# Two-layer sequence block: long-convolution mixer, pooling mixer and squared-ReLU MLPs

A Trainium2 kernel in Tile, and a series of changes to it. Each change is traced through the code, then its result is given.

A `Stream` loads weights on the sync queue into four `raw` tiles, and splits each into a float32r high part on ScalarE and a low part on VectorE, held in rings of weight tiles. TensorE multiplies these parts with the split activations in `xT`, `YT` or the `ft` tiles, accumulating three products per term in PSUM banks. The first phase runs 48 projection tiles, with hooks that compute the filter, its transforms and the convolution between them; the later phases run the output projection, the pooling mixer and two MLPs. At a layer boundary `unit_pass` runs the same pieces once per token half, and its slots hold transposes, residual adds and weight splits. `tc.manual_schedule()` keeps the written order on each engine, and the tracked accesses and tile slots order the engines against each other.

## The inputs

The reference program's inputs, by name, type and shape:

~~~text
x: float32 [1, 256, 2048]
norm_g: float32 [2, 4, 2048]
mix_w_in: float32 [1, 2048, 6144]
hy_short_w: float32 [1, 3, 3072]
hy_short_b: float32 [1, 3072]
hy_filt_w1: float32 [1, 33, 64]
hy_filt_b1: float32 [1, 64]
hy_filt_w2: float32 [1, 64, 64]
hy_filt_b2: float32 [1, 64]
hy_filt_w3: float32 [1, 64, 2048]
hy_filt_b3: float32 [1, 2048]
hy_freq: float32 [1, 64]
hy_bias: float32 [1, 1024]
sc_conv_w: float32 [1, 3, 1024]
mix_w_out: float32 [1, 2048, 2048]
pool_w: float32 [1, 4, 512, 512]
pool_scale: float32 [1, 2048]
mlp_w1: float32 [2, 2048, 8192]
mlp_w2: float32 [2, 8192, 2048]
~~~

## The kernel

This version passes the check below.

~~~python
import math
from contextlib import ExitStack
import numpy as np
import concourse.bass as bass
import concourse.tile as tile
from concourse import mybir
from concourse._compat import with_exitstack
from concourse.masks import make_identity
F32 = mybir.dt.float32
F32R = mybir.dt.float32r
AF = mybir.ActivationFunctionType
ALU = mybir.AluOpType
PSUM = bass.MemoryType.PSUM
AX = mybir.AxisListType
P = 128
L = 256
D = 2048
KT = D // P
DFF = 4 * D
DH = D // 2
EPS = 1e-6
POOL_WINDOWS = (2, 4, 8, 16)
EMB = 33
BANDW = 400
ZSEQ = []
for _q in range(4):
    for _c in (2 * _q, 2 * _q + 1):
        ZSEQ += [("x1", _c), ("v", _c)]
    ZSEQ += [("x0", 2 * _q), ("x0", 2 * _q + 1)]
    for _c in (2 * _q, 2 * _q + 1):
        ZSEQ += [("gc", _c), ("xv", _c), ("gb", _c)]
ZBASE = {"x0": 0, "x1": 8, "v": 16, "gb": 24, "gc": 32, "xv": 40}
O_G0A, O_G2A, O_G0B, O_G2B = 0, 16, 32, 48
O_HYW, O_HYB, O_SCW, O_INV = 64, 136, 160, 184
NPAR = 192
class Stream:
    RAW = 4
    def __init__(self, nc, raw_pool):
        self.nc, self.raw_pool = nc, raw_pool
        self.items = []
        self.raws = {}
        self.parts = {}
        self.n_dma = self.n_split = 0
        self.released = 0
        self.weight_no = 0
        self.rings = []
        self.ring_at = 0
        self.history = {}
        self.ahead = 4
        self.half = []
        self.held = False
    def add_ring(self, pool, tag, bufs):
        self.rings += [(pool, tag, bufs)] * bufs
        self.history[tag] = []
    def weight(self, ap):
        self.items.append(("w", ap, self.weight_no))
        self.weight_no += 1
        return self.weight_no - 1
    def raw(self, ap, fn):
        self.items.append(("r", ap, fn))
    def call(self, fn):
        self.items.append(("c", None, fn))
    def _dma(self):
        i = self.n_dma
        kind, ap, what = self.items[i]
        if kind == "c":
            what()
        else:
            t = self.raw_pool.tile([P, 1024], F32, tag="raw", name="raw")
            self.nc.sync.dma_start(out=t, in_=ap)
            self.raws[i] = t
        self.n_dma += 1
    def hi(self, upto):
        if self.n_split >= self.n_dma:
            return False
        i = self.n_split
        kind, ap, what = self.items[i]
        if kind == "w":
            if what > upto:
                return False
            pool, tag, bufs = self.rings[self.ring_at % len(self.rings)]
            old = self.history[tag]
            if len(old) >= bufs and old[-bufs] >= self.released:
                return False
            old.append(what)
            self.ring_at += 1
            hi = pool.tile([P, 1024], F32R, tag=tag + "h", name="whi", bufs=bufs)
            lo = pool.tile([P, 1024], F32R, tag=tag + "l", name="wlo", bufs=bufs)
            self.nc.scalar.copy(hi, self.raws[i])
            self.half.append((i, what, hi, lo))
        elif kind == "r":
            what(self.raws.pop(i))
        self.n_split += 1
        return True
    def lo(self):
        if not self.half:
            return False
        i, what, hi, lo = self.half.pop(0)
        self.nc.vector.tensor_tensor(lo, self.raws.pop(i), hi.bitcast(F32), ALU.subtract)
        self.parts[what] = (hi, lo)
        return True
    def load(self):
        moved = False
        while self.n_dma < len(self.items) and len(self.raws) < self.RAW:
            self._dma()
            moved = True
        return moved
    def pump(self, at):
        while True:
            moved = self.load()
            if not self.held or at not in self.parts:
                upto = at if self.held else at + self.ahead
                moved = self.hi(upto) or moved
                while self.half and (not self.held or self.half[0][1] <= at):
                    moved = self.lo()
            if not moved:
                return
    def get(self, n):
        if n not in self.parts:
            self.pump(n)
        return self.parts[n]
    def done(self, n):
        del self.parts[n]
        assert n == self.released
        self.released += 1
@with_exitstack
def trunk(ctx: ExitStack, tc: tile.TileContext, x, xT_d, win_d, wout_d, w1s_d, w1_d, w2_d, pw_d,
          par_d, gb_d, fw1_d, fp_d, fw2_d, fw3_d, fbias_d, embT_d, window_d, tk_d, t4_d, band_d, out):
    nc = tc.nc
    ctx.enter_context(tc.manual_schedule())
    common = ctx.enter_context(tc.tile_pool(name="common", bufs=1))
    ps = ctx.enter_context(tc.tile_pool(name="ps", bufs=6, space=PSUM))
    pst = ctx.enter_context(tc.tile_pool(name="pst", bufs=2, space=PSUM))
    S = Stream(nc, ctx.enter_context(tc.tile_pool(name="raw", bufs=Stream.RAW)))
    S.add_ring(ctx.enter_context(tc.tile_pool(name="sa", bufs=5)), "sa", 5)
    def bank():
        return ps.tile([P, 512], F32, tag="mm", name="mm")
    def tbank():
        return pst.tile([P, 512], F32, tag="tr", name="tr")
    mm = nc.tensor.matmul
    V, A = nc.vector, nc.scalar
    xT = common.tile([P, KT, 512], F32R, name="xT")
    ident = common.tile([P, P], F32, name="ident")
    par = common.tile([P, NPAR], F32, name="par")
    eps = common.tile([P, 1], F32, name="eps")
    st = common.tile([P, 48], F32, name="st")
    A.dma_start(out=par, in_=par_d)
    make_identity(nc, ident)
    V.memset(eps, EPS)
    A.copy(st[:, 46:47], eps)
    pre = {}
    def w_b(src):
        return [S.weight(src[:, h * 1024:(h + 1) * 1024]) for h in range(2)]
    def w_a(src, n):
        return [S.weight(src[:, h * 1024:(h + 1) * 1024]) for h in range(n)]
    def split_to(hi, lo, src, scale=None):
        if scale is None:
            A.copy(hi, src)
            V.tensor_tensor(lo, src, hi.bitcast(F32), ALU.subtract)
        else:
            A.activation(hi, src, AF.Copy, scale=scale)
            V.scalar_tensor_tensor(lo, src, scale, hi.bitcast(F32), ALU.mult, ALU.subtract)
    def b_tile(pieces, width):
        acc = bank()
        for h, n in enumerate(pieces):
            S.pump(n)
            hi, lo = S.get(n)
            for kk in range(8):
                k = 8 * h + kk
                a, b = hi[:, kk * P:(kk + 1) * P], lo[:, kk * P:(kk + 1) * P]
                if width == 512:
                    mm(acc, a, xT[:, k, :], start=k == 0, stop=False)
                else:
                    mm(acc[:, :256], a, xT[:, k, 0:256], start=k == 0, stop=False)
                    mm(acc[:, :256], a, xT[:, k, 256:512], start=False, stop=False)
                mm(acc[:, :256], b, xT[:, k, 0:256], start=False, stop=k == 15)
            S.done(n)
        return acc
    def a_piece(acc, t, src, k0, part, first, last):
        hi, lo = part
        for kk in range(2):
            sh = src(k0 + kk)[:, t * P:(t + 1) * P]
            sl = src(k0 + kk)[:, 256 + t * P:256 + (t + 1) * P]
            a, b = hi[:, kk * 512:(kk + 1) * 512], lo[:, kk * 512:(kk + 1) * 512]
            mm(acc, sh, a, start=first and kk == 0, stop=False)
            mm(acc, sh, b, start=False, stop=False)
            mm(acc, sl, a, start=False, stop=last and kk == 1)
    def a_chunk(pieces, src):
        accs = [bank(), bank()]
        for i, n in enumerate(pieces):
            S.pump(n)
            part = S.get(n)
            for t in range(2):
                a_piece(accs[t], t, src, 2 * i, part, i == 0, i == len(pieces) - 1)
            S.done(n)
        return accs
    right = ExitStack()
    yp = right.enter_context(tc.tile_pool(name="yt", bufs=1, side="right"))
    YT = yp.tile([P, KT, 512], F32R, name="YT")
    fft = ExitStack()
    fp = fft.enter_context(tc.tile_pool(name="fft", bufs=1))
    tk = fp.tile([P, 2, 4, 256], F32R, name="tk")
    t4 = fp.tile([P, 2, 4, 256], F32R, name="t4")
    h2T = fp.tile([EMB * 2 - 1, 256], F32, name="h2T")
    fw1 = fp.tile([EMB, 64], F32, name="fw1")
    fw2 = fp.tile([64, 64], F32, name="fw2")
    fpar = fp.tile([64, 3], F32, name="fpar")
    embT = fp.tile([EMB, 256], F32, name="embT")
    r_bc = fp.tile([P, 256], F32, name="r_bc")
    zpads = [fp.tile([P, 258], F32, name=f"zp{i}") for i in range(3)]
    for t_, d_ in ((embT, embT_d), (fw1, fw1_d), (fpar, fp_d), (fw2, fw2_d)):
        A.dma_start(out=t_, in_=d_)
    for z in zpads:
        V.memset(z[:, 0:258:257], 0.0)
    V.memset(h2T[64:65, :], 1.0)
    def take_xT(q):
        def fn(raw):
            for kk in range(4):
                k = 4 * q + kk
                split_to(xT[:, k, 0:256], xT[:, k, 256:512], raw[:, kk * 256:(kk + 1) * 256],
                         par[:, O_G0A + k:O_G0A + k + 1])
        return fn
    def take_x(i):
        def fn(raw):
            A.activation(raw, raw, AF.Square, accum_out=st[:, i:i + 1])
            if i == 3:
                for t in range(2):
                    rsqrt_of(st[:, 2 * t:2 * t + 2], t)
        return fn
    def take_table(dst, i):
        def fn(raw):
            A.copy(dst[:, i].rearrange("p a b -> p (a b)"), raw)
        return fn
    def rsqrt_of(parts, t):
        w = st[:, 16 + 8 * t:24 + 8 * t]
        r = st[:, 8 + 4 * t:9 + 4 * t]
        V.tensor_reduce(w[:, 0:1], parts, axis=AX.X, op=ALU.add)
        A.activation(w[:, 1:2], w[:, 0:1], AF.Sqrt, bias=eps, scale=1.0 / D)
        V.tensor_scalar(w[:, 2:3], w[:, 0:1], 1.0 / D, EPS, ALU.mult, ALU.add)
        V.reciprocal(w[:, 3:4], w[:, 1:2])
        V.scalar_tensor_tensor(w[:, 4:5], w[:, 3:4], w[:, 3:4], w[:, 2:3], ALU.mult, ALU.mult)
        V.tensor_scalar(w[:, 5:6], w[:, 4:5], -0.5, 1.5, ALU.mult, ALU.add)
        V.tensor_tensor(r, w[:, 3:4], w[:, 5:6], ALU.mult)
        return r
    windows = {}
    def load_window(q):
        def fn():
            w = fp.tile([P, 2, 512], F32, name="win")
            w3 = fp.tile([65, 512], F32, name="fw3")
            bias = fp.tile([1, 256], F32, name="fbias")
            nc.sync.dma_start(out=w, in_=window_d[q])
            nc.sync.dma_start(out=w3, in_=fw3_d[q])
            nc.sync.dma_start(out=bias, in_=fbias_d[:, q * 256:(q + 1) * 256])
            windows[q] = w, w3, bias
        return fn
    def xT_piece(q):
        S.raw(xT_d[:, q * 1024:(q + 1) * 1024], take_xT(q))
    zt = []
    first = win_d[0]
    xT_piece(0)
    zt.append([S.weight(first[:, 0:1024])])
    xT_piece(1)
    xT_piece(2)
    zt[0].append(S.weight(first[:, 1024:2048]))
    xT_piece(3)
    for i in range(4):
        zt.append(w_b(win_d[1 + i]))
        S.raw(x[i // 2][:, (i % 2) * 1024:(i % 2 + 1) * 1024], take_x(i))
    zt.append(w_b(win_d[5]))
    S.call(load_window(0))
    for i in range(2):
        zt.append(w_b(win_d[6 + i]))
        S.raw(tk_d[:, i * 1024:(i + 1) * 1024], take_table(tk, i))
    for i in range(2):
        zt.append(w_b(win_d[8 + i]))
        S.raw(t4_d[:, i * 1024:(i + 1) * 1024], take_table(t4, i))
    for f in range(10, 48):
        if f in (12, 22, 34):
            S.call(load_window({12: 1, 22: 2, 34: 3}[f]))
        zt.append(w_b(win_d[f]))
    wout = [w_a(wout_d[n], 8) for n in range(4)]
    mlp1, mlp2 = [], []
    poolw = None
    for l in range(2):
        m1 = []
        m2 = []
        if l == 1:
            poolw = [w_a(pw_d[g], 2) for g in range(4)]
        for g in range(4):
            if g == 0:
                m1.append(("skew", w_a(w1s_d[l], 8)))
                fs = range(4, 16)
            else:
                fs = range(16 * g, 16 * g + 16)
            for f in fs:
                m1.append(("b", w_b(w1_d[l, f - 4])))
            m2.append([w_a(w2_d[l, g, n], 8) for n in range(4)])
        mlp1.append(m1)
        mlp2.append(m2)
    def filter_layer(acc, bias, dst):
        a = fp.tile([64, 256], F32, tag="fa", name="fa", bufs=1)
        k_ = fp.tile([64, 256], F32, tag="fk", name="fk", bufs=1)
        V.tensor_scalar(a, acc, bias, fpar[:, 1:2], ALU.add, ALU.mult)
        V.tensor_scalar(k_, a, 1.0 / (2.0 * math.pi), 12582912.0, ALU.mult, ALU.add)
        V.tensor_scalar(k_, k_, 12582912.0, None, ALU.subtract)
        V.scalar_tensor_tensor(a, k_, -6.28125, a, ALU.mult, ALU.add)
        V.scalar_tensor_tensor(a, k_, -(2.0 * math.pi - 6.28125), a, ALU.mult, ALU.add)
        V.tensor_scalar(a, a, -3.1415925, 3.1415925, ALU.max, ALU.min)
        A.activation(dst, a, AF.Sin)
    h1T = fp.tile([64, 256], F32, name="h1T")
    def filter_1():
        acc = tbank()
        mm(acc[:64, :256], fw1, embT, start=True, stop=True)
        filter_layer(acc[:64, :256], fpar[:, 0:1], h1T)
    def filter_2():
        acc = tbank()
        mm(acc[:64, :256], fw2, h1T, start=True, stop=True)
        filter_layer(acc[:64, :256], fpar[:, 2:3], h2T[0:64, :])
        A.activation(st[:, 47:48], eps, AF.Sqrt)
    sds, kqs = {}, {}
    def filter_3(q):
        sd = fp.tile([P, 2, 2, 512], F32R, tag="sd", name="sd")
        win, w3, bias = windows.pop(q)
        for l in range(2):
            acc = tbank()
            for s in range(2):
                mm(acc[:, s * 256:(s + 1) * 256], h2T[:, l * P:(l + 1) * P],
                   w3[:, s * 256:(s + 1) * 256], start=True, stop=True)
            h = fp.tile([P, 512], F32, tag="t2", name="fh", bufs=3)
            V.tensor_tensor(h, acc, win[:, l], ALU.mult)
            if l == 0:
                V.tensor_tensor(h[0:1, 0:256], h[0:1, 0:256], bias, ALU.add)
                V.memset(h[0:1, 256:512], 0.0)
            c = fp.tile([P, 512], F32, tag="t2", name="fc", bufs=3)
            V.tensor_tensor(c[:, 0:256], h[:, 0:256], h[:, 256:512], ALU.add)
            V.tensor_tensor(c[:, 256:512], h[:, 0:256], h[:, 256:512], ALU.subtract)
            split_to(sd[:, l, 0], sd[:, l, 1], c)
        sds[q] = sd
    def dft(acc, f, tab, hi, lo):
        for part in range(2):
            o = acc[:, part * 256:(part + 1) * 256]
            n = 0
            for s in range(2):
                th = tab[:, s, 2 * part, f * P:(f + 1) * P]
                tl = tab[:, s, 2 * part + 1, f * P:(f + 1) * P]
                h_, l_ = hi(s, part), lo(s, part)
                for a, b in ((th, h_), (th, l_), (tl, h_)):
                    mm(o, a, b, start=n == 0, stop=n == 5)
                    n += 1
    def filter_4(q):
        sd = sds.pop(q)
        kq = fp.tile([P, 2, 768], F32, tag="kq", name="kq")
        for f in range(2):
            acc = tbank()
            dft(acc, f, tk, lambda s, p_: sd[:, s, 0, p_ * 256:(p_ + 1) * 256],
                lambda s, p_: sd[:, s, 1, p_ * 256:(p_ + 1) * 256])
            A.copy(kq[:, f, 0:512], acc)
            A.copy(kq[:, f, 512:768], acc[:, 0:256])
        kqs[q] = kq
    us, Us, Pq, x0s = {}, {}, {}, {}
    def to_tokens(c):
        q = c // 2
        if c % 2 == 0:
            Us[q] = (fp.tile([P, 2, 256], F32R, tag="uh", name="uh", bufs=2),
                     fp.tile([P, 2, 256], F32R, tag="ul", name="ul", bufs=2))
        u = us.pop(c)
        acc = tbank()
        for s in range(2):
            nc.tensor.transpose(acc[:, s * P:(s + 1) * P], u[:, s * P:(s + 1) * P], ident)
        at = slice((c % 2) * P, (c % 2) * P + P)
        src = acc[:, 0:256].rearrange("p (s c) -> p s c", s=2)
        split_to(Us[q][0][:, :, at], Us[q][1][:, :, at], src)
    def conv_forward(q):
        uh, ul = Us.pop(q)
        kq = kqs.pop(q)
        ph = fp.tile([P, 2, 512], F32R, tag="ph", name="ph")
        pl = fp.tile([P, 2, 512], F32R, tag="pl", name="pl")
        for f in range(2):
            acc = tbank()
            dft(acc, f, t4, lambda s, p_: uh[:, s, :], lambda s, p_: ul[:, s, :])
            a = fp.tile([P, 512], F32, tag="t2", name="pa", bufs=3)
            b = fp.tile([P, 512], F32, tag="t2", name="pb", bufs=3)
            o = fp.tile([P, 512], F32, tag="t2", name="po", bufs=3)
            V.tensor_tensor(a, acc, kq[:, f, 0:512], ALU.mult)
            V.tensor_tensor(b, acc, kq[:, f, 256:768], ALU.mult)
            V.tensor_tensor(o[:, 0:256], a[:, 0:256], a[:, 256:512], ALU.subtract)
            V.tensor_tensor(o[:, 256:512], b[:, 0:256], b[:, 256:512], ALU.add)
            split_to(ph[:, f], pl[:, f], o)
        Pq[q] = (ph, pl)
    def conv_inverse(q):
        ph, pl = Pq.pop(q)
        for cc in range(2):
            c = 2 * q + cc
            acc = tbank()
            o = acc[:, 0:256]
            n = 0
            for f in range(2):
                for part in range(2):
                    at = slice(part * 256 + cc * P, part * 256 + cc * P + P)
                    th, tl = t4[:, f, 2 * part], t4[:, f, 2 * part + 1]
                    for a, b in ((ph[:, f, at], th), (ph[:, f, at], tl), (pl[:, f, at], th)):
                        mm(o, a, b, start=n == 0, stop=n == 11)
                        n += 1
            y = fp.tile([P, 256], F32, tag="t1", name="y", bufs=3)
            V.tensor_tensor(y, o, x0s.pop(c), ALU.mult)
            split_to(YT[:, c, 0:256], YT[:, c, 256:512], y)
    n_pad = [0]
    x1s, gcs, ybs = {}, {}, {}
    def pad():
        n_pad[0] += 1
        return zpads[n_pad[0] % 3]
    def conv3(dst, z, w, bias):
        if bias is None:
            A.activation(dst, z[:, 1:257], AF.Copy, scale=w(1))
        else:
            A.activation(dst, z[:, 1:257], AF.Identity, bias=bias, scale=w(1))
        V.scalar_tensor_tensor(dst, z[:, 0:256], w(0), dst, ALU.mult, ALU.add)
        V.scalar_tensor_tensor(dst, z[:, 2:258], w(2), dst, ALU.mult, ALU.add)
    def t1(tag="t1", bufs=3):
        return fp.tile([P, 256], F32, tag=tag, name=tag, bufs=bufs)
    def after(kind, c, acc):
        z = acc[:, 0:256]
        if kind in ("x0", "x1", "v"):
            F = ZBASE[kind] + c
            zp = pad()
            V.tensor_tensor(zp[:, 1:257], z, r_bc, ALU.mult)
            d = t1("x0", 3) if kind == "x0" else t1("x1", 2) if kind == "x1" else t1()
            conv3(d, zp, lambda j: par[:, O_HYW + 3 * F + j:O_HYW + 3 * F + j + 1],
                  par[:, O_HYB + F:O_HYB + F + 1])
            if kind == "x0":
                x0s[c] = d
            elif kind == "x1":
                x1s[c] = d
            else:
                u = t1("u", 2)
                V.tensor_tensor(u, d, x1s.pop(c), ALU.mult)
                us[c] = u
        elif kind == "gc":
            g = t1("gc", 2)
            V.tensor_tensor(g, z, r_bc, ALU.mult)
            gcs[c] = g
        elif kind == "xv":
            w = t1()
            V.tensor_tensor(w, z, r_bc, ALU.mult)
            zp = pad()
            V.tensor_tensor(zp[:, 1:257], w, gcs.pop(c), ALU.mult)
            d = t1("yb", 2)
            conv3(d, zp, lambda j: par[:, O_SCW + 3 * c + j:O_SCW + 3 * c + j + 1], None)
            ybs[c] = d
        else:
            w = t1()
            V.tensor_tensor(w, z, r_bc, ALU.mult)
            y = t1()
            V.tensor_tensor(y, w, ybs.pop(c), ALU.mult)
            split_to(YT[:, 8 + c, 0:256], YT[:, 8 + c, 256:512], y)
    def spread_r():
        acc = tbank()
        for t in range(2):
            rb = fp.tile([P, P], F32, tag="rb", name="rb", bufs=2)
            V.tensor_scalar(rb, ident, 0.0, st[:, 8 + 4 * t:9 + 4 * t], ALU.mult, ALU.add)
            mm(acc[:, t * P:(t + 1) * P], rb, ident, start=True, stop=True)
        A.copy(r_bc, acc[:, 0:256])
    hooks = {}
    def at(step, fn, *a):
        hooks.setdefault(step, []).append((fn, a))
    at(6, filter_1)
    at(8, filter_2)
    for q in range(4):
        b = 12 * q
        first_step = 9 if q == 0 else b + 2
        at(first_step, filter_3, q)
        at(first_step + 2, filter_4, q)
        at(b + 5, to_tokens, 2 * q)
        at(b + 6, to_tokens, 2 * q + 1)
        at(max(first_step + 3, b + 7), conv_forward, q)
        at(max(first_step + 5, b + 9), conv_inverse, q)
    waiting = []
    for i, (kind, c) in enumerate(ZSEQ):
        acc = b_tile(zt[i], 256)
        if i == 4:
            spread_r()
        if i >= 4:
            for w in waiting:
                after(*w)
            waiting = []
        waiting.append((kind, c, acc))
        for fn, a in hooks.get(i, []):
            fn(*a)
    for w in waiting:
        after(*w)
    fft.close()
    late = ExitStack()
    lp = late.enter_context(tc.tile_pool(name="late", bufs=1))
    S.add_ring(late.enter_context(tc.tile_pool(name="sb", bufs=3)), "sb", 3)
    S.ahead = 7
    xt = lp.tile([P, 2, D], F32, name="xt")
    ac = lp.tile([P, 2, D], F32, name="ac")
    for t in range(2):
        nc.gpsimd.dma_start(out=xt[:, t], in_=x[t])
    def spread(row):
        g = lp.tile([P, D], F32, tag="g", name="g", bufs=2)
        nc.gpsimd.dma_start(out=g, in_=gb_d[row:row + 1, :].to_broadcast([P, D]))
        return g
    def ch(n):
        return slice(n * 512, (n + 1) * 512)
    def junk():
        return lp.tile([P, 512], F32, tag="w2", name="junk", bufs=2)
    def sums(t, n, src):
        A.activation(junk(), src, AF.Square, accum_out=st[:, 4 * t + n:4 * t + n + 1])
    def x_sums(t):
        for n in range(4):
            A.activation(junk(), xt[:, t, ch(n)], AF.Square, accum_out=st[:, 32 + 4 * t + n:33 + 4 * t + n])
    def m_rms(t):
        return rsqrt_of(st[:, 4 * t:4 * t + 4], t)
    def x_rms(t):
        rsqrt_of(st[:, 32 + 4 * t:36 + 4 * t], t)
    def inv_square(t):
        x_sums(t)
        w = st[:, 42 + 2 * t:44 + 2 * t]
        V.tensor_reduce(w[:, 0:1], st[:, 32 + 4 * t:36 + 4 * t], axis=AX.X, op=ALU.add)
        V.tensor_scalar(w[:, 1:2], w[:, 0:1], 1.0 / D, EPS, ALU.mult, ALU.add)
        V.reciprocal(st[:, 40 + t:41 + t], w[:, 1:2])
    def residual(t, n):
        V.scalar_tensor_tensor(xt[:, t, ch(n)], ac[:, t, ch(n)], st[:, 8 + 4 * t:9 + 4 * t], xt[:, t, ch(n)],
                               ALU.mult, ALU.add)
    def x_to_features(t, n, goff, by_scalar=False):
        accs = [bank(), bank()] if n % 2 else [tbank(), tbank()]
        part = [accs[kk % 2][:, (kk // 2) * P:(kk // 2 + 1) * P] for kk in range(4)]
        for kk in range(4):
            k = 4 * n + kk
            nc.tensor.transpose(part[kk], xt[:, t, k * P:(k + 1) * P], ident)
        if by_scalar:
            z = lp.tile([P, 4, P], F32, tag="w2", name="zf", bufs=2)
            for kk in range(4):
                k = 4 * n + kk
                A.activation(z[:, kk], part[kk], AF.Copy, scale=par[:, goff + k:goff + k + 1])
            split_to(xT[:, 4 * n:4 * n + 4, t * P:(t + 1) * P], xT[:, 4 * n:4 * n + 4, 256 + t * P:256 + (t + 1) * P], z)
            return
        for kk in range(4):
            k = 4 * n + kk
            split_to(xT[:, k, t * P:(t + 1) * P], xT[:, k, 256 + t * P:256 + (t + 1) * P], part[kk],
                     par[:, goff + k:goff + k + 1])
    def units_of(pieces):
        return [(n, 2 * i, 0, i == 0, i == len(pieces) - 1) for i, n in enumerate(pieces)]
    def unit_pass(units, t, src, post, slots, release):
        acc = None
        for u, (n, k0, ai, first_, last_) in enumerate(units):
            for f in slots.get(u, ()):
                f()
            S.pump(n)
            part = S.get(n)
            if first_:
                acc = bank()
            a_piece(acc, t, src, k0, part, first_, last_)
            if release:
                S.done(n)
                S.pump(n + 1)
            if last_:
                post(t, ai, acc)
        for f in slots.get("end", ()):
            f()
    def steps(*fs):
        return [lambda f=f: f[0](*f[1:]) for f in fs]
    def hi():
        S.load()
        S.hi(10 ** 9)
    def lo():
        S.lo()
        S.load()
    def boundary(units, src, post, uslots, switch, units2, src2, post2, vslots, wslots):
        unit_pass(units, 0, src, post, {"end": steps((m_rms, 0), *[(residual, 0, n) for n in range(4)])}, False)
        S.held = True
        unit_pass(units, 1, src, post, uslots, True)
        switch()
        unit_pass(units2, 0, src2, post2, vslots, False)
        S.held = "held" in wslots
        unit_pass(units2, 1, src2, post2, wslots, True)
    X, R, H_, L_ = x_to_features, residual, (hi,), (lo,)
    g1 = spread(0)
    def after_out(t, n, acc):
        V.tensor_tensor(ac[:, t, ch(n)], acc, g1[:, ch(n)], ALU.mult)
        sums(t, n, acc)
    ysrc = lambda k: YT[:, k]
    xsrc = lambda k: xT[:, k]
    for n in range(3):
        for t, acc in enumerate(a_chunk(wout[n], ysrc)):
            after_out(t, n, acc)
    class Mlp:
        def __init__(self, l, g3row):
            self.stack = ExitStack()
            self.pool = self.stack.enter_context(tc.tile_pool(name=f"ft{l}", bufs=4, side="right"))
            self.g3 = spread(g3row)
            self.todo = list(mlp1[l])
            self.w2 = mlp2[l]
            self.f0 = self.tile()
            self.first = units_of(self.todo.pop(0)[1])
            self.waiting = []
        def tile(self):
            return self.pool.tile([P, 4, 512], F32R, tag="ft", name="ft")
        def post_first(self, t, ai, acc):
            s = lp.tile([P, 512], F32, tag="w2", name="rl", bufs=2)
            A.activation(s, acc, AF.Relu)
            f = lp.tile([P, 512], F32, tag="w2f", name="ff", bufs=1)
            V.scalar_tensor_tensor(f, acc, 0.0, s, ALU.max, ALU.mult)
            self.waiting.append((t, f))
        def turn_first(self):
            for t, f in self.waiting:
                tr = tbank()
                for kk in range(4):
                    nc.tensor.transpose(tr[:, kk * P:(kk + 1) * P], f[:, kk * P:(kk + 1) * P], ident)
                split_to(self.f0[:, :, t * P:(t + 1) * P], self.f0[:, :, 256 + t * P:256 + (t + 1) * P],
                         tr.rearrange("p (a b) -> p a b", a=4))
            self.waiting = []
        def after_b(self, acc, dst):
            sb = lp.tile([P, 256], F32, tag="w1", name="sb", bufs=3)
            A.copy(sb, acc[:, 256:512])
            z = lp.tile([P, 256], F32, tag="w1", name="z", bufs=3)
            V.tensor_tensor(z, acc[:, 0:256], sb, ALU.add)
            f = lp.tile([P, 256], F32, tag="w1", name="f", bufs=3)
            V.scalar_tensor_tensor(f, z, 0.0, z, ALU.max, ALU.mult)
            split_to(dst[:, 0:256], dst[:, 256:512], f)
        def after_2(self, t, n, acc, g):
            r2 = st[:, 40 + t:41 + t]
            o = ac[:, t, ch(n)]
            if g == 0:
                A.activation(o, acc, AF.Copy, scale=r2)
            else:
                V.scalar_tensor_tensor(o, acc, r2, o, ALU.mult, ALU.add)
            if g == 3:
                sums(t, n, o)
                V.tensor_tensor(o, o, self.g3[:, ch(n)], ALU.mult)
        def run(self):
            for g in range(4):
                fts = [self.f0] if g == 0 else []
                pend = None
                for i in range(12 if g == 0 else 16):
                    if i % 4 == 0:
                        cur = self.tile()
                        fts.append(cur)
                    _, pieces = self.todo.pop(0)
                    acc = b_tile(pieces, 512)
                    if g == 0 and i == 0:
                        self.turn_first()
                        for t in range(2):
                            inv_square(t)
                    if pend is not None:
                        self.after_b(*pend)
                    pend = (acc, cur[:, i % 4])
                self.after_b(*pend)
                fsrc = lambda k, fts=fts: fts[k // 4][:, k % 4]
                for n in range(4):
                    if g == 3 and n == 3:
                        return units_of(self.w2[g][n]), fsrc
                    for t, acc in enumerate(a_chunk(self.w2[g][n], fsrc)):
                        self.after_2(t, n, acc, g)
        def post_last(self, t, ai, acc):
            self.after_2(t, 3, acc, 3)
    box = {}
    def to_mlp0():
        right.close()
        box["m"] = Mlp(0, 1)
    class Later:
        def __init__(self, f):
            self.f = f
        def __call__(self, *a):
            return self.f()(*a)
    def first_units(l):
        return units_of(mlp1[l][0][1])
    turn = Later(lambda: box["m"].turn_first)
    boundary(
        units_of(wout[3]), ysrc, lambda t, ai, acc: after_out(t, 3, acc),
        {2: steps(H_), 3: steps((X, 0, 0, O_G2A), H_, L_), 4: steps((X, 0, 1, O_G2A), H_, L_),
         5: steps((X, 0, 2, O_G2A), H_, L_), 6: steps((X, 0, 3, O_G2A), H_, L_), 7: steps(H_),
         "end": steps(H_, L_, (m_rms, 1), (R, 1, 0), (R, 1, 1), H_)},
        to_mlp0, first_units(0), xsrc, Later(lambda: box["m"].post_first),
        {0: steps((R, 1, 2), (R, 1, 3)), 1: steps(L_), 3: steps(L_), 4: steps(L_), 6: steps((X, 1, 0, O_G2A)),
         7: steps((X, 1, 1, O_G2A))},
        {1: steps((X, 1, 2, O_G2A)), 3: steps((X, 1, 3, O_G2A)), 5: [turn]})
    m0 = box["m"]
    units, fsrc = m0.run()
    bstack = ExitStack()
    Z = {}
    def to_pool():
        m0.stack.close()
        bp = bstack.enter_context(tc.tile_pool(name="bp", bufs=1, side="right"))
        box["bp"] = bp
        box["band"] = bp.tile([P, 4, BANDW], F32R, name="band")
        nc.gpsimd.dma_start(out=box["band"], in_=band_d)
        box["psb"] = spread(2)
        box["g1b"] = spread(3)
    def after_z(t, g, acc):
        bufs = 4 if t == 0 else 2
        zh = box["bp"].tile([P, 512], F32R, tag=f"zh{t}", name="zh", bufs=bufs)
        zl = box["bp"].tile([P, 512], F32R, tag=f"zl{t}", name="zl", bufs=bufs)
        split_to(zh, zl, acc, st[:, 8 + 4 * t:9 + 4 * t])
        Z[t, g] = (zh, zl)
    def pool_sums(t, g):
        acc = bank()
        n = 0
        for s in range(2):
            at = (0, 144, 128, 272)[2 * t + s]
            for z in Z[s, g]:
                mm(acc, box["band"][:, g, at:at + P], z, start=n == 0, stop=n == 3)
                n += 1
        o = ac[:, t, ch(g)]
        iv = O_INV + 4 * t + g
        V.scalar_tensor_tensor(o, acc, par[:, iv:iv + 1], box["psb"][:, ch(g)], ALU.mult, ALU.mult)
        sums(t, g, o)
    def pool_gain(t, g):
        o = ac[:, t, ch(g)]
        V.tensor_tensor(o, o, box["g1b"][:, ch(g)], ALU.mult)
    def pool_group(g):
        for t in range(2):
            pool_sums(t, g)
        for t in range(2):
            pool_gain(t, g)
    punits = []
    for g in range(4):
        for i, n in enumerate(poolw[g]):
            punits.append((n, 4 * g + 2 * i, g, i == 0, i == 1))
    boundary(
        units, fsrc, m0.post_last,
        {2: steps(H_), 3: steps((X, 0, 0, O_G0B), H_, L_), 4: steps((X, 0, 1, O_G0B), H_, L_),
         5: steps((X, 0, 2, O_G0B), H_, L_), 6: steps((X, 0, 3, O_G0B), L_), 7: steps((x_sums, 0)),
         "end": steps(H_, (m_rms, 1), (R, 1, 0), (R, 1, 1), (R, 1, 2), (R, 1, 3), L_, (x_rms, 0))},
        to_pool, punits, xsrc, after_z,
        {1: steps(H_, L_), 2: steps(H_, L_), 4: steps(H_, L_, (x_sums, 1)), 6: steps((X, 1, 0, O_G0B)),
         7: steps((X, 1, 1, O_G0B), (x_rms, 1))},
        {"held": (), 1: steps((X, 1, 2, O_G0B)), 3: steps((X, 1, 3, O_G0B)), 4: steps((pool_group, 0), H_),
         5: steps(L_), 6: steps((pool_group, 1), H_), 7: steps(L_), "end": steps((pool_group, 2), H_)})
    pool_sums(0, 3)
    pool_sums(1, 3)
    m_rms(0)
    R(0, 0)
    R(0, 1)
    X(0, 0, O_G2B, True)
    pool_gain(0, 3)
    R(0, 2)
    lo()
    X(0, 1, O_G2B, True)
    R(0, 3)
    hi()
    lo()
    bstack.close()
    m1 = Mlp(1, 4)
    unit_pass(
        m1.first, 0, xsrc, m1.post_first,
        {1: steps((X, 0, 2, O_G2B, True), H_, L_), 2: steps((m_rms, 1), (pool_gain, 1, 3)),
         3: steps((X, 0, 3, O_G2B, True), H_, L_), 4: steps(H_, L_, (R, 1, 0), (R, 1, 1)),
         5: steps(H_, L_, (R, 1, 2), (R, 1, 3)), 7: steps((X, 1, 0, O_G2B, True))}, False)
    S.held = False
    unit_pass(m1.first, 1, xsrc, m1.post_first,
              {1: steps((X, 1, 1, O_G2B, True)), 3: steps((X, 1, 2, O_G2B, True)), 5: steps((X, 1, 3, O_G2B, True)),
               6: steps((m1.turn_first,))}, True)
    units, fsrc = m1.run()
    def finish(t):
        m_rms(t)
        for n in range(4):
            residual(t, n)
            nc.sync.dma_start(out=out[t][:, ch(n)], in_=xt[:, t, ch(n)])
    unit_pass(units, 0, fsrc, m1.post_last, {"end": steps((finish, 0))}, False)
    unit_pass(units, 1, fsrc, m1.post_last, {"end": steps((finish, 1))}, True)
    m1.stack.close()
    late.close()
def _constants():
    f32 = np.float32
    t = np.linspace(0.0, 1.0, L, dtype=f32)[:, None]
    w_pos = (f32(2.0 * math.pi) * np.arange(L, dtype=f32)[:, None]) / f32(L)
    bands = np.linspace(1e-4, 15.0, 16, dtype=f32)[None, :]
    ang = (w_pos * bands).astype(f32).astype(np.float64)
    emb = np.concatenate([t, np.cos(ang), -np.sin(ang)], axis=-1).astype(f32)
    deltas = np.linspace(math.log(1e-2) / 1.5, math.log(1e-2) / 0.3, DH, dtype=f32)[None, :]
    window = np.exp((-t * np.abs(deltas)).astype(f32).astype(np.float64)).astype(f32)
    w = window.reshape(2, P, 4, 256).transpose(2, 1, 0, 3)
    window = np.concatenate([w, w], axis=-1)
    def parts(m):
        hi = m.astype(f32).view(np.uint32)
        hi = ((hi + np.uint32(0x7FF) + ((hi >> np.uint32(12)) & np.uint32(1))) & np.uint32(0xFFFFF000)).view(f32)
        return hi, (m - hi).astype(f32)
    def table(arg, scale):
        rows = [*parts(np.cos(arg) * scale), *parts(np.sin(arg) * scale)]
        a = np.stack(rows, axis=1)
        return np.ascontiguousarray(a.reshape(2, P, 4, 256).transpose(1, 0, 2, 3)).reshape(P, 2048)
    n = np.arange(256, dtype=np.float64)
    f = (2.0 * n + 1.0) * math.pi / 512.0
    tk = table(n[:, None] * f[None, :], 1.0 / 256.0)
    t4 = table((n[:, None] + 0.5) * f[None, :], 1.0)
    band = np.zeros((P, 4, BANDW), f32)
    inv = np.zeros((P, 2, 4), f32)
    pos = np.arange(L)
    for g, wd in enumerate(POOL_WINDOWS):
        r = wd // 2
        cnt = np.minimum(pos + r + 1, L) - np.maximum(pos - r, 0)
        full = (np.abs(pos[:, None] - pos[None, :]) <= r).astype(f32)
        full[pos, pos] -= cnt
        band[:, g, 0:144] = full[:P, 0:144]
        band[:, g, 256:400] = full[P:, 112:256]
        inv[:, :, g] = (f32(1.0) / cnt.astype(f32)).reshape(2, P).T
    return dict(embT=np.ascontiguousarray(emb.T), window=np.ascontiguousarray(window), tk=tk, t4=t4, band=band), inv
def _arrange(x, norm_g, mix_w_in, hy_short_w, hy_short_b, hy_filt_w1, hy_filt_b1, hy_filt_w2, hy_filt_b2,
             hy_filt_w3, hy_filt_b3, hy_freq, hy_bias, sc_conv_w, mix_w_out, pool_w, pool_scale, mlp_w1, mlp_w2):
    c = np.ascontiguousarray
    consts, inv = _constants()
    chan = lambda v: v.reshape(-1, P).T
    def features(w):
        return c(w.reshape(KT, P, -1, P).transpose(2, 1, 0, 3)).reshape(-1, P, KT * P)
    def tokens(w, kt):
        return c(w.reshape(kt, P, -1, 512).transpose(2, 1, 0, 3)).reshape(-1, P, kt * 512)
    order = [ZBASE[kind] + i for kind, i in ZSEQ]
    win = features(mix_w_in[0])[order]
    par = np.concatenate(
        [chan(norm_g[0, 0]), chan(norm_g[0, 2]), chan(norm_g[1, 0]), chan(norm_g[1, 2]),
         hy_short_w[0].reshape(3, 24, P).transpose(2, 1, 0).reshape(P, 72), chan(hy_short_b[0]),
         sc_conv_w[0].reshape(3, 8, P).transpose(2, 1, 0).reshape(P, 24), inv.reshape(P, 8)], axis=1)
    return dict(
        x=c(x.reshape(2, P, D)),
        xT=c(x[0].T.reshape(KT, P, L).transpose(1, 0, 2)).reshape(P, KT * L),
        win=win,
        wout=tokens(mix_w_out[0], KT),
        w1s=np.stack([tokens(mlp_w1[l][:, :512], KT)[0] for l in range(2)]),
        w1=np.stack([features(mlp_w1[l][:, 512:]) for l in range(2)]),
        w2=np.stack([np.stack([tokens(mlp_w2[l, g * 2048:(g + 1) * 2048], KT) for g in range(4)]) for l in range(2)]),
        pw=np.stack([tokens(pool_w[0, g], 4)[0] for g in range(4)]),
        par=c(par),
        gb=c(np.stack([norm_g[0, 1], norm_g[0, 3], pool_scale[0], norm_g[1, 1], norm_g[1, 3]])),
        fw1=c(hy_filt_w1[0]),
        fp=c(np.stack([hy_filt_b1[0], hy_freq[0], hy_filt_b2[0]], axis=1)),
        fw2=c(hy_filt_w2[0]),
        fw3=c(np.concatenate([hy_filt_w3[0], hy_filt_b3[0][None]], axis=0)
              .reshape(65, 2, 4, 256).transpose(2, 0, 1, 3)).reshape(4, 65, 512),
        fbias=c(hy_bias[0][None]),
        **consts,
    )
_ORDER = ["x", "xT", "win", "wout", "w1s", "w1", "w2", "pw", "par", "gb", "fw1", "fp", "fw2", "fw3", "fbias",
          "embT", "window", "tk", "t4", "band"]
def kernel(**inputs):
    import concourse.bacc as bacc
    from concourse.bass_utils import run_bass_kernel_spmd
    arrays = {f"in_{k}": v for k, v in _arrange(**{k: np.asarray(v) for k, v in inputs.items()}).items()}
    nc = bacc.Bacc("TRN2", target_bir_lowering=False, num_devices=1)
    args = []
    for name in _ORDER:
        a = arrays[f"in_{name}"]
        args.append(nc.dram_tensor(f"in_{name}", a.shape, mybir.dt.from_np(a.dtype), kind="ExternalInput").ap())
    out = nc.dram_tensor("out_0", (2, P, D), F32, kind="ExternalOutput").ap()
    with tile.TileContext(nc) as tc:
        trunk(tc, *args, out)
    r = run_bass_kernel_spmd(nc, [arrays], core_ids=[0])
    return r.results[0]["out_0"].reshape(1, L, D)
~~~

## The check

Each version is built for the chip and then run in the instruction-level simulator with its race detector on. The run must end, and the outputs must be finite and agree with the reference within bounds. A version can fail by a data race (a PSUM bank conflict among them), a semaphore race, a deadlock, NaN or inf, wrong values, a read of memory that it has not written, or a refusal by the build. The simulator fills memory that was never written with NaN and refuses most reads of bytes that still belong to an earlier tile. Tile gives a tile its slot at its first write; tiles of one tag take their slots in the order in which the code first writes them, while other ready work may be reordered; a deadlock over slots is found when the kernel is built.

## Change 1, to the kernel above

~~~diff
--- before.py
+++ after.py
@@ -667,15 +667,18 @@
     def first_units(l):
         return units_of(mlp1[l][0][1])
     turn = Later(lambda: box["m"].turn_first)
+    def XS(t, n, goff):
+        x_to_features(t, n, goff, True)
+    g = O_G2A
     boundary(
         units_of(wout[3]), ysrc, lambda t, ai, acc: after_out(t, 3, acc),
-        {2: steps(H_), 3: steps((X, 0, 0, O_G2A), H_, L_), 4: steps((X, 0, 1, O_G2A), H_, L_),
-         5: steps((X, 0, 2, O_G2A), H_, L_), 6: steps((X, 0, 3, O_G2A), H_, L_), 7: steps(H_),
-         "end": steps(H_, L_, (m_rms, 1), (R, 1, 0), (R, 1, 1), H_)},
+        {2: steps(H_), 3: steps((XS, 0, 0, g), L_), 4: steps((XS, 0, 1, g), H_), 5: steps((XS, 0, 2, g), L_, H_),
+         6: steps((XS, 0, 3, g)), 7: steps(H_),
+         "end": steps(L_, (m_rms, 1), (R, 1, 0), L_, (R, 1, 1), H_, L_)},
         to_mlp0, first_units(0), xsrc, Later(lambda: box["m"].post_first),
-        {0: steps((R, 1, 2), (R, 1, 3)), 1: steps(L_), 3: steps(L_), 4: steps(L_), 6: steps((X, 1, 0, O_G2A)),
-         7: steps((X, 1, 1, O_G2A))},
-        {1: steps((X, 1, 2, O_G2A)), 3: steps((X, 1, 3, O_G2A)), 5: [turn]})
+        {0: steps((R, 1, 2), H_), 1: steps(L_), 2: steps((R, 1, 3), H_), 3: steps(L_), 6: steps((XS, 1, 0, g)),
+         7: steps((XS, 1, 1, g))},
+        {1: steps((XS, 1, 2, g)), 3: steps((XS, 1, 3, g)), 5: [turn]})
     m0 = box["m"]
     units, fsrc = m0.run()
     bstack = ExitStack()
~~~

The change moves the first boundary's feature transposes to the `by_scalar` path through `XS` and redistributes the `hi`, `lo` and residual steps over its slots. Two things are to be checked: whether the `zf`, `junk` and `rl` tiles can share the two slots of tag `w2` without a cycle of waits, and whether every weight has both halves written before `a_piece` reads them.

With `by_scalar`, `zf` is written by four `A.activation` calls and read by the `split_to` of the same call. `junk` has no reader. `rl` is read by the `V.scalar_tensor_tensor` in the same `post_first`. Every `w2` tile thus has its last access in the code before the next `w2` tile's first write. A write that needs a slot waits only on earlier instructions, and none of those waits on it, so two slots cause no circle. `ff` has one slot, and `turn` in slot 5 reads the t = 0 tile before `post_first` writes the t = 1 tile after unit 7.

`rings` has 5 + 3 = 8 entries, so `hi` gives weight n the slot of weight n − 8 after its release. The second pass releases all eight pieces of `wout[3]`, enough for the eight pieces of `first_units(0)`. The steps call `hi` and `lo` seven times each. For any piece left over, `S.pump(n)` runs `hi(n)` and `lo` when `n` is not in `parts`, and `parts[what]` is set only after both writes. `S.get(n)` and `a_piece` follow that pump. `(R, 1, 2)` and the moved `(R, 1, 3)` still stand before the `XS` calls that read their columns.

Verdict: it passes the check.

Result: the version passed the check.

## Change 2, on top of change 1

~~~diff
--- before.py
+++ after.py
@@ -46,7 +46,7 @@
         self.rings = []
         self.ring_at = 0
         self.history = {}
-        self.ahead = 4
+        self.ahead = 3
         self.half = []
         self.held = False
     def add_ring(self, pool, tag, bufs):
@@ -220,12 +220,16 @@
                 split_to(xT[:, k, 0:256], xT[:, k, 256:512], raw[:, kk * 256:(kk + 1) * 256],
                          par[:, O_G0A + k:O_G0A + k + 1])
         return fn
+    rbs = []
     def take_x(i):
         def fn(raw):
             A.activation(raw, raw, AF.Square, accum_out=st[:, i:i + 1])
             if i == 3:
                 for t in range(2):
-                    rsqrt_of(st[:, 2 * t:2 * t + 2], t)
+                    r = rsqrt_of(st[:, 2 * t:2 * t + 2], t)
+                    rb = fp.tile([P, P], F32, tag="rb", name="rb", bufs=2)
+                    V.tensor_scalar(rb, ident, 0.0, r, ALU.mult, ALU.add)
+                    rbs.append(rb)
         return fn
     def take_table(dst, i):
         def fn(raw):
@@ -456,18 +460,16 @@
     def spread_r():
         acc = tbank()
         for t in range(2):
-            rb = fp.tile([P, P], F32, tag="rb", name="rb", bufs=2)
-            V.tensor_scalar(rb, ident, 0.0, st[:, 8 + 4 * t:9 + 4 * t], ALU.mult, ALU.add)
-            mm(acc[:, t * P:(t + 1) * P], rb, ident, start=True, stop=True)
+            mm(acc[:, t * P:(t + 1) * P], rbs[t], ident, start=True, stop=True)
         A.copy(r_bc, acc[:, 0:256])
     hooks = {}
     def at(step, fn, *a):
         hooks.setdefault(step, []).append((fn, a))
     at(6, filter_1)
-    at(8, filter_2)
+    at(7, filter_2)
     for q in range(4):
         b = 12 * q
-        first_step = 9 if q == 0 else b + 2
+        first_step = 8 if q == 0 else b + 2
         at(first_step, filter_3, q)
         at(first_step + 2, filter_4, q)
         at(b + 5, to_tokens, 2 * q)
@@ -479,6 +481,8 @@
         acc = b_tile(zt[i], 256)
         if i == 4:
             spread_r()
+        if i == 4:
+            S.ahead = 4
         if i >= 4:
             for w in waiting:
                 after(*w)
@@ -491,14 +495,14 @@
     fft.close()
     late = ExitStack()
     lp = late.enter_context(tc.tile_pool(name="late", bufs=1))
-    S.add_ring(late.enter_context(tc.tile_pool(name="sb", bufs=3)), "sb", 3)
-    S.ahead = 7
+    S.add_ring(late.enter_context(tc.tile_pool(name="sb", bufs=4)), "sb", 4)
+    S.ahead = 8
     xt = lp.tile([P, 2, D], F32, name="xt")
     ac = lp.tile([P, 2, D], F32, name="ac")
     for t in range(2):
         nc.gpsimd.dma_start(out=xt[:, t], in_=x[t])
     def spread(row):
-        g = lp.tile([P, D], F32, tag="g", name="g", bufs=2)
+        g = lp.tile([P, D], F32, tag="g", name="g")
         nc.gpsimd.dma_start(out=g, in_=gb_d[row:row + 1, :].to_broadcast([P, D]))
         return g
     def ch(n):
@@ -683,16 +687,20 @@
     units, fsrc = m0.run()
     bstack = ExitStack()
     Z = {}
+    def load_scale(g):
+        box["psb", g] = box["bp"].tile([P, 512], F32, tag="psb", name="psb", bufs=2)
+        nc.gpsimd.dma_start(out=box["psb", g], in_=gb_d[2:3, ch(g)].to_broadcast([P, 512]))
     def to_pool():
         m0.stack.close()
         bp = bstack.enter_context(tc.tile_pool(name="bp", bufs=1, side="right"))
         box["bp"] = bp
         box["band"] = bp.tile([P, 4, BANDW], F32R, name="band")
         nc.gpsimd.dma_start(out=box["band"], in_=band_d)
-        box["psb"] = spread(2)
+        for g in range(2):
+            load_scale(g)
         box["g1b"] = spread(3)
     def after_z(t, g, acc):
-        bufs = 4 if t == 0 else 2
+        bufs = 4 if t == 0 else 1
         zh = box["bp"].tile([P, 512], F32R, tag=f"zh{t}", name="zh", bufs=bufs)
         zl = box["bp"].tile([P, 512], F32R, tag=f"zl{t}", name="zl", bufs=bufs)
         split_to(zh, zl, acc, st[:, 8 + 4 * t:9 + 4 * t])
@@ -707,7 +715,7 @@
                 n += 1
         o = ac[:, t, ch(g)]
         iv = O_INV + 4 * t + g
-        V.scalar_tensor_tensor(o, acc, par[:, iv:iv + 1], box["psb"][:, ch(g)], ALU.mult, ALU.mult)
+        V.scalar_tensor_tensor(o, acc, par[:, iv:iv + 1], box["psb", g], ALU.mult, ALU.mult)
         sums(t, g, o)
     def pool_gain(t, g):
         o = ac[:, t, ch(g)]
@@ -717,20 +725,23 @@
             pool_sums(t, g)
         for t in range(2):
             pool_gain(t, g)
+        if g < 2:
+            load_scale(g + 2)
     punits = []
     for g in range(4):
         for i, n in enumerate(poolw[g]):
             punits.append((n, 4 * g + 2 * i, g, i == 0, i == 1))
+    g = O_G0B
     boundary(
         units, fsrc, m0.post_last,
-        {2: steps(H_), 3: steps((X, 0, 0, O_G0B), H_, L_), 4: steps((X, 0, 1, O_G0B), H_, L_),
-         5: steps((X, 0, 2, O_G0B), H_, L_), 6: steps((X, 0, 3, O_G0B), L_), 7: steps((x_sums, 0)),
-         "end": steps(H_, (m_rms, 1), (R, 1, 0), (R, 1, 1), (R, 1, 2), (R, 1, 3), L_, (x_rms, 0))},
+        {2: steps(H_), 3: steps((XS, 0, 0, g), L_), 4: steps((XS, 0, 1, g), H_), 5: steps((X, 0, 2, g), L_, H_),
+         6: steps((X, 0, 3, g)), 7: steps(H_, (x_sums, 0)),
+         "end": steps(L_, (m_rms, 1), (R, 1, 0), (x_rms, 0), L_, (R, 1, 1))},
         to_pool, punits, xsrc, after_z,
-        {1: steps(H_, L_), 2: steps(H_, L_), 4: steps(H_, L_, (x_sums, 1)), 6: steps((X, 1, 0, O_G0B)),
-         7: steps((X, 1, 1, O_G0B), (x_rms, 1))},
-        {"held": (), 1: steps((X, 1, 2, O_G0B)), 3: steps((X, 1, 3, O_G0B)), 4: steps((pool_group, 0), H_),
-         5: steps(L_), 6: steps((pool_group, 1), H_), 7: steps(L_), "end": steps((pool_group, 2), H_)})
+        {0: steps(H_), 1: steps(L_, (R, 1, 2)), 2: steps(H_, (R, 1, 3)), 3: steps(L_, H_), 4: steps(L_, (x_sums, 1)),
+         6: steps((XS, 1, 0, g)), 7: steps((X, 1, 1, g), (x_rms, 1))},
+        {"held": (), 1: steps((X, 1, 2, g)), 3: steps((X, 1, 3, g), (pool_group, 0), H_),
+         4: steps(L_), 5: steps((pool_group, 1), H_), 6: steps(L_), 7: steps((pool_group, 2), H_)})
     pool_sums(0, 3)
     pool_sums(1, 3)
     m_rms(0)
~~~

The change builds `rb` early, enlarges `sb`, single-buffers `g` and `zh1`/`zl1`, loads `psb` quarters two at a time through `load_scale`, and reschedules the second boundary. Two things are to be checked: whether each `pool_group` reads its `zh1`/`zl1` before `after_z` writes the next group's, and whether the `g1b` load can complete without waiting on work that follows `pool_gain` of group 0.

A slot runs before its unit, and `post` runs after a unit that has `last_`. `punits` has two units per group, so `after_z(1, g)` follows units 1, 3, 5 and 7. `pool_group` for groups 0, 1 and 2 stands in slots 3, 5 and 7. The matmuls that read `Z[1, g]` are thus written before the `split_to` that fills the next `zh1` and `zl1`, and one slot of each suffices. Group 3 is followed by `pool_sums(0, 3)` and `pool_sums(1, 3)`. `Z[0, g]` has four slots for four groups.

The gpsimd order is `band`, `psb` quarters 0 and 1, then `g1b`. The two quarters find two empty slots. The single `g` slot was held by layer 0's `g3`, whose last reader, `self.after_2(t, 3, acc, 3)` for t = 1, precedes `to_pool`. The `g1b` load therefore waits on nothing after `pool_gain` of group 0. Quarter 2's load is written after that `pool_gain` and behind `g1b`, and takes the slot that group 0 has finished reading. `spread(4)` waits for `pool_gain(1, 3)`, and no gpsimd load stands behind it. In SBUF, `g` gives up the 8 KiB that `sb` gains.

Verdict: it passes the check.

Result: the version passed the check.

## Change 3, on top of change 1

~~~diff
--- before.py
+++ after.py
@@ -498,7 +498,7 @@
     for t in range(2):
         nc.gpsimd.dma_start(out=xt[:, t], in_=x[t])
     def spread(row):
-        g = lp.tile([P, D], F32, tag="g", name="g", bufs=2)
+        g = lp.tile([P, D], F32, tag="g", name="g")
         nc.gpsimd.dma_start(out=g, in_=gb_d[row:row + 1, :].to_broadcast([P, D]))
         return g
     def ch(n):
~~~

The change drops `bufs=2` from the `g` tile in `spread`, so every row loaded by `spread` shares the pool's single slot. Two things are to be checked: whether `psb` and `g1b`, both taken in `to_pool`, are never needed at the same time, and whether `g1` and each `g3` have had their last read before the next `spread` must complete.

`spread` takes its tile from `lp` under tag `g`, and that pool has `bufs=1`. `to_pool` calls `spread(2)` for `psb` and at once `spread(3)` for `g1b`. `psb` takes the slot, and `g1b` can be written only after the last reader of `psb`, which is `pool_sums(1, 3)`. In `pool_group(0)`, `pool_gain(0, 0)` reads `box["g1b"]` and is written before every `pool_sums` of groups 1, 2 and 3. VectorE keeps the written order under `tc.manual_schedule()`, and the Trainium skill's PSUM page calls its queue strict FIFO. So `g1b` waits for `psb`, `psb` for `pool_sums(1, 3)`, that for `pool_gain(0, 0)`, and that for `g1b`: one slot, two tiles live together. The `lo` of slot 5 stands behind the same `pool_gain`, so its `raw` tile is never released, and the four-slot weight stream stops too.

`g1` is last read by `after_out(t, 3, acc)` for t = 1, before `to_mlp0`. Layer 0's `g3` is last read in `post_last` for t = 1, before `to_pool`. `spread(4)` waits for `pool_gain(1, 3)` with no gpsimd load behind it. These hand over; `psb` and `g1b` cannot.

Verdict: it deadlocks.

Result: the version deadlocked.

~~~text
DeadlockException: Deadlock detected!
Tile g_10682 (needed by I-10683, InstDMACopy from kernel.py::502) is waiting for a slot of tag 'g' (without tag= or offset=, a tile's tag is its name) of pool 'late' (bufs=1); all of that tag's slots are held by g_10680.
Tile raw_10904 (needed by I-10905, InstDMACopy from kernel.py::70) is waiting for a slot of tag 'raw' (without tag= or offset=, a tile's tag is its name) of pool 'raw' (bufs=4); all of that tag's slots are held by raw_10665, raw_10695, raw_10711, raw_10734.
If the tiles on a line above must be live at the same time, raise bufs= for their tag or give some of them another tag.
  line 849, in kernel: with tile.TileContext(nc) as tc:
~~~

## Change 4, on top of change 1

~~~diff
--- before.py
+++ after.py
@@ -464,10 +464,10 @@
     def at(step, fn, *a):
         hooks.setdefault(step, []).append((fn, a))
     at(6, filter_1)
-    at(8, filter_2)
+    at(7, filter_2)
     for q in range(4):
         b = 12 * q
-        first_step = 9 if q == 0 else b + 2
+        first_step = 8 if q == 0 else b + 2
         at(first_step, filter_3, q)
         at(first_step + 2, filter_4, q)
         at(b + 5, to_tokens, 2 * q)
@@ -479,6 +479,8 @@
         acc = b_tile(zt[i], 256)
         if i == 4:
             spread_r()
+        if i == 4:
+            S.ahead = 4
         if i >= 4:
             for w in waiting:
                 after(*w)
@@ -498,7 +500,7 @@
     for t in range(2):
         nc.gpsimd.dma_start(out=xt[:, t], in_=x[t])
     def spread(row):
-        g = lp.tile([P, D], F32, tag="g", name="g", bufs=2)
+        g = lp.tile([P, D], F32, tag="g", name="g")
         nc.gpsimd.dma_start(out=g, in_=gb_d[row:row + 1, :].to_broadcast([P, D]))
         return g
     def ch(n):
@@ -683,6 +685,9 @@
     units, fsrc = m0.run()
     bstack = ExitStack()
     Z = {}
+    def load_scale(g):
+        box["psb", g] = box["bp"].tile([P, 512], F32, tag="psb", name="psb", bufs=2)
+        nc.gpsimd.dma_start(out=box["psb", g], in_=gb_d[2:3, ch(g)].to_broadcast([P, 512]))
     def to_pool():
         m0.stack.close()
         bp = bstack.enter_context(tc.tile_pool(name="bp", bufs=1, side="right"))
~~~

The change runs `filter_2` and the first `filter_3` chain one step earlier, sets `S.ahead` to its existing value, single-buffers `g` in `spread`, and defines an uncalled `load_scale`. Two things are to be checked: whether `windows[0]`, `tk` and `t4` are filled before the earlier filter and convolution steps read them, and whether `psb` and `g1b` can be served in turn by one `g` slot.

`load_window(0)` stands in the stream after weight 11, the two `tk` pieces stand before weight 16, and the two `t4` pieces before weight 20. `hi` walks the items in order, so `b_tile(zt[i], 256)`, which needs weights 2i and 2i + 1, carries the stream past everything in front of them. `filter_3(0)` now runs at step 8, after weight 17; `filter_4(0)` at step 10, after weight 21; `conv_forward(0)` at step 11. All three inputs are filled in time, and `filter_2` at step 7 follows `filter_1` at step 6.

`g` in `spread` now has the one slot of `lp`. `to_pool` calls `spread(2)` for `psb` and then `spread(3)` for `g1b`. `pool_sums` still reads `box["psb"]`, up to `pool_sums(1, 3)`, so `psb` keeps the slot until then. On VectorE, `pool_gain(0, 0)` is written before the `pool_sums` of groups 1 to 3, and it reads `g1b`. `g1b` waits for the slot of `psb`, whose release waits behind `pool_gain(0, 0)`, which waits for `g1b`. The `lo` steps after it stop as well, the four `raw` slots stay held, and nothing can move.

Verdict: it deadlocks.

Result: the version deadlocked.

~~~text
DeadlockException: Deadlock detected!
Tile g_10682 (needed by I-10683, InstDMACopy from kernel.py::504) is waiting for a slot of tag 'g' (without tag= or offset=, a tile's tag is its name) of pool 'late' (bufs=1); all of that tag's slots are held by g_10680.
Tile raw_10904 (needed by I-10905, InstDMACopy from kernel.py::70) is waiting for a slot of tag 'raw' (without tag= or offset=, a tile's tag is its name) of pool 'raw' (bufs=4); all of that tag's slots are held by raw_10665, raw_10695, raw_10711, raw_10734.
If the tiles on a line above must be live at the same time, raise bufs= for their tag or give some of them another tag.
  line 854, in kernel: with tile.TileContext(nc) as tc:
~~~

## Change 5, to the kernel above

~~~diff
--- before.py
+++ after.py
@@ -491,8 +491,8 @@
     fft.close()
     late = ExitStack()
     lp = late.enter_context(tc.tile_pool(name="late", bufs=1))
-    S.add_ring(late.enter_context(tc.tile_pool(name="sb", bufs=3)), "sb", 3)
-    S.ahead = 7
+    S.add_ring(late.enter_context(tc.tile_pool(name="sb", bufs=4)), "sb", 4)
+    S.ahead = 8
     xt = lp.tile([P, 2, D], F32, name="xt")
     ac = lp.tile([P, 2, D], F32, name="ac")
     for t in range(2):
~~~

The change gives the `sb` ring a fourth pair of weight tiles and raises `S.ahead` from 7 to 8. Two things are to be checked: whether the larger `sb` pool fits in a partition beside `raw`, `sa`, `common`, `late` and the right-side pools, and whether `Stream.hi` takes a ring slot only after the weight that held it has been released.

A weight part is `[P, 1024]` of four-byte elements, 4 KiB per partition, and each ring entry has a `whi` and a `wlo`. `sb` with four entries asks for 4 × 2 × 4 = 32 KiB. The Trainium skill's SBUF page gives about 208 KiB usable per partition. `raw` takes 16 KiB and `sa` 40 KiB. `common` takes over 33 KiB, of which `xT` is 32. `late` takes 16 for `xt`, 16 for `ac`, 16 for two `g`, 4 for `w2`, 2 for `w2f` and 3 for `w1`: 57 KiB. On the right side `YT` is still open with 32 KiB. These add up to more than 178 KiB, so less than 30 KiB remains for a pool of 32.

`hi` returns without a tile while `old[-bufs] >= self.released`, and `released` grows only in `done`, which is called after the matmuls of that weight. With nine ring entries, eight unreleased pieces still fit. That order is sound, but the pool `sb` cannot be placed, so the build refuses it.

Verdict: the build refuses it.

Result: the version was refused by the build.

~~~text
ValueError: Not enough space for pool "sb" with 32 kb per partition, max_allocated=0 in MemoryType.SB. There was 29.375 kb per partition left
  Pool allocated at kernel.py:494
  line 847, in kernel: trunk(tc, *args, out)
~~~

## Change 6, on top of change 2

~~~diff
--- before.py
+++ after.py
@@ -740,8 +740,8 @@
         to_pool, punits, xsrc, after_z,
         {0: steps(H_), 1: steps(L_, (R, 1, 2)), 2: steps(H_, (R, 1, 3)), 3: steps(L_, H_), 4: steps(L_, (x_sums, 1)),
          6: steps((XS, 1, 0, g)), 7: steps((X, 1, 1, g), (x_rms, 1))},
-        {"held": (), 1: steps((X, 1, 2, g)), 3: steps((X, 1, 3, g), (pool_group, 0), H_),
-         4: steps(L_), 5: steps((pool_group, 1), H_), 6: steps(L_), 7: steps((pool_group, 2), H_)})
+        {"held": (), 1: steps((X, 1, 2, g)), 3: steps((X, 1, 3, g)), 4: steps((pool_group, 0), H_),
+         5: steps(L_), 6: steps((pool_group, 1), H_), 7: steps(L_), "end": steps((pool_group, 2), H_)})
     pool_sums(0, 3)
     pool_sums(1, 3)
     m_rms(0)
~~~

The change moves `pool_group` for groups 0, 1 and 2 from slots 3, 5 and 7 to slots 4, 6 and `"end"`, with the `hi` and `lo` steps between them. Two things are to be checked: whether `after_z(1, g + 1)` can obtain the single `zh1`/`zl1` slots while `pool_group(g)` is still to come, and whether each `psb` quarter arrives before `pool_sums` reads it.

`after_z(1, g)` follows unit 2g + 1, so the write of `zh1` for group 1 after unit 3 is now in the code before `pool_group(0)` in slot 4. ScalarE's write and VectorE's `zl1` write wait for the readers of group 0, which are the `pool_sums` matmuls on TensorE. Those need `band`, `Z[0, 0]`, `Z[1, 0]` and two PSUM banks. The `Z` parts come from earlier `after_z` calls, ahead of the waiting writes. Of six `mm` banks, at most three are held, by the accumulator of `after_z(1, 1)` and by the two of `X(1, 3)`, so two are available. TensorE does not wait on the stalled writes; it finishes, the two slots are released, and both writes go on. Slots 6 and `"end"` repeat this with `after_z(1, 2)` and `after_z(1, 3)`.

Quarters 0 and 1 of `psb` are loaded in `to_pool`, ahead of `g1b`. `load_scale(2)` ends `pool_group(0)` and takes quarter 0's slot, already read; its reader comes in `"end"`. `load_scale(3)` ends `pool_group(1)` and takes quarter 1's slot; `pool_sums(0, 3)` is written after the boundary. Each load is written before its reader, and the tracked access orders them.

Verdict: it passes the check.

Result: the version passed the check.
